# A change to a kernel

A Trainium2 kernel in Tile. Each change is traced through the code before it is run; then its result is given, and at the end why.

## The inputs

From the reference program:

~~~python
D_MODEL = 2048
BATCH = 1
SEQ = 256
DEPTH = 1
CHUNK = 64
Q_BLOCK = 128
PLE_DIM = 256
EPS = 1e-6
DN_HEADS = 8
DN_HEAD_DIM = 128
DN_WIDTH = DN_HEADS * DN_HEAD_DIM
CONV_K = 4
MLA_HEADS = 8
MLA_NOPE = 128
MLA_ROPE = 64
MLA_V = 128
KV_RANK = 512
MLA_WIDTH = MLA_HEADS * MLA_V
ROPE_BASE = 10000.0
D_FF = 4 * D_MODEL
IN_SIZES = (DN_WIDTH, DN_WIDTH, DN_WIDTH, DN_WIDTH, DN_HEADS, DN_HEADS,
            MLA_HEADS * (MLA_NOPE + MLA_ROPE), KV_RANK, MLA_ROPE, D_MODEL, D_MODEL)
D_IN = sum(IN_SIZES)
kernel_name = "hybrid_gdn_mla_parallel_block"
_drawn_inputs = setup_inputs
def setup_inputs(seed: int = 0) -> dict:
    key = jax.random.key(seed)
    ks = iter(jax.random.split(key, 40))
    f32 = jnp.float32
    def nrm(shape, fan_in):
        return jax.random.normal(next(ks), shape, f32) * (fan_in ** -0.5)
    def gain(n):
        return 1.0 + 0.02 * jax.random.normal(next(ks), (DEPTH, n), f32)
    x = jax.random.normal(next(ks), (BATCH, SEQ, D_MODEL), f32)
    p = jax.random.normal(next(ks), (DEPTH, BATCH, SEQ, PLE_DIM), f32)
    offset = jax.random.randint(next(ks), (BATCH,), 0, 4096, dtype=jnp.int32)
    positions = offset[:, None] + jnp.arange(SEQ, dtype=jnp.int32)[None, :]
    dt = jnp.exp(jax.random.uniform(next(ks), (DEPTH, DN_HEADS), f32,
                                    minval=math.log(1e-3), maxval=math.log(0.1)))
    dt_bias = dt + jnp.log(-jnp.expm1(-dt))
    a_log = jnp.log(jax.random.uniform(next(ks), (DEPTH, DN_HEADS), f32, minval=1.0, maxval=16.0))
    return {
        "x": x,
        "p": p,
        "positions": positions,
        "mix_norm": gain(D_MODEL),
        "w_in": nrm((DEPTH, D_MODEL, D_IN), D_MODEL),
        "conv_w": nrm((DEPTH, CONV_K, 3 * DN_WIDTH), CONV_K),
        "dt_bias": dt_bias,
        "a_log": a_log,
        "dn_out_norm": gain(DN_HEAD_DIM),
        "ckv_norm": gain(KV_RANK),
        "w_kv_up": nrm((DEPTH, KV_RANK, MLA_HEADS * (MLA_NOPE + MLA_V)), KV_RANK),
        "q_nope_norm": gain(MLA_NOPE),
        "q_rope_norm": gain(MLA_ROPE),
        "k_nope_norm": gain(MLA_NOPE),
        "k_rope_norm": gain(MLA_ROPE),
        "w_branch_a": nrm((DEPTH, DN_WIDTH, D_MODEL), DN_WIDTH),
        "w_branch_b": nrm((DEPTH, MLA_WIDTH, D_MODEL), MLA_WIDTH),
        "w_out": nrm((DEPTH, D_MODEL, D_MODEL), D_MODEL),
        "mlp_norm": gain(D_MODEL),
        "w_mlp_up": nrm((DEPTH, D_MODEL, D_FF), D_MODEL),
        "w_mlp_down": nrm((DEPTH, D_FF, D_MODEL), D_FF),
        "ple_norm": gain(D_MODEL),
        "w_ple_gate": nrm((DEPTH, D_MODEL, D_MODEL), D_MODEL),
        "w_ple": nrm((DEPTH, PLE_DIM, D_MODEL), PLE_DIM),
    }
def setup_inputs(seed=0):
    import zlib
    import numpy as np
    out = dict(_drawn_inputs(seed))
    spreads = {}
    factors = {'mix_norm': 4.806,
     'dn_out_norm': 21.584,
     'ckv_norm': 31.628,
     'q_nope_norm': 30.144,
     'q_rope_norm': 49.169,
     'k_nope_norm': 30.826,
     'k_rope_norm': 45.279,
     'mlp_norm': 13.577,
     'ple_norm': 200.0,
     'w_ple_gate': 23.128,
     'p': 8.0,
     'w_ple': 8.0}
    for name, (base, spread) in spreads.items():
        noise = np.random.default_rng([zlib.crc32(name.encode()), seed]).standard_normal(out[name].shape)
        drawn = base * np.exp(spread * noise) if base else spread * noise
        out[name] = __import__('jax').numpy.asarray(drawn.astype(out[name].dtype))
    for name, factor in factors.items():
        out[name] = (out[name] * factor).astype(out[name].dtype)
    return out
~~~

## The kernel

This version passes the check below. Parts that the changes do not touch are left out, as marked.

~~~python
from contextlib import ExitStack
import numpy as np
import concourse.bass as bass
import concourse.tile as tile
from concourse import mybir
from concourse._compat import with_exitstack
F32 = mybir.dt.float32
F32R = mybir.dt.float32r
I32 = mybir.dt.int32
AF = mybir.ActivationFunctionType
ALU = mybir.AluOpType
AX = mybir.AxisListType
PSUM = bass.MemoryType.PSUM
P = 128
T = 256
NT = 2
D = 2048
KD = D // P
EPS = 1e-6
HD = 128
NH = 8
ROPE = 64
QW = 192
SCALE = float(QW) ** -0.5
BIG = 1.0e30
C_K = 1024
C_V = 2048
C_Z = 3072
C_B = 4096
C_MQ = 4112
C_CKV = 5648
C_KR = 6160
C_GA = 6224
C_GB = 8272
BASE = 32
LEVELS = (32, 64)
STRIP = 8
NPIECE = 5
NSPIN = 10
SKEW = 64
PAD = 80
def _round12(v):
    m, e = np.frexp(v)
    return np.ldexp(np.round(m * 4096.0) / 4096.0, e)
# ... lines 45 to 47 left out
    cols, at, n = [], {}, 0
    def put(name, a):
        nonlocal n
        a = np.broadcast_to(np.asarray(a, np.float32), (P, a.shape[-1]))
        at[name] = (n, n + a.shape[-1])
        n += a.shape[-1]
        cols.append(a)
# ... lines 55 to 61 left out
        same = row // (2 * b) == col // (2 * b)
# ... lines 63 to 70 left out
    half = ROPE // 2
# ... lines 72 to 74 left out
    for _ in range(NPIECE):
# ... lines 76 to 80 left out
CST, AT = _constants()
ROWS = (("mlp_norm", 16), ("ple_norm", 16), ("ckv_norm", 4),
        ("dn_out_norm", 1), ("q_nope_norm", 1), ("k_nope_norm", 1))
GCOL, NROWS = {}, 0
# ... lines 85 to 87 left out
P_CONV = NROWS
P_HW = P_CONV + 96
P_RG = P_HW + 16
P_POS = P_RG + 2 * ROPE
NPAR = P_POS + NT
XG = 2 * T
def _parameters(v):
    by_p = lambda a: np.ascontiguousarray(np.asarray(a, np.float32).reshape(-1, P).T)
    every = lambda a: np.broadcast_to(np.asarray(a, np.float32).reshape(1, -1), (P, a.size))
    cols = [by_p(v[name][0]) for name, _ in ROWS]
    cols.append(by_p(v["conv_w"][0]))
    cols += [every(v["a_log"][0]), every(v["dt_bias"][0]), every(v["q_rope_norm"][0]), every(v["k_rope_norm"][0])]
    pos = np.ascontiguousarray(np.asarray(v["positions"][0], np.int32).reshape(NT, P).T)
    cols.append(pos.view(np.float32))
    return np.ascontiguousarray(np.concatenate(cols, axis=1))
def _by_feature(a, nk):
    return np.ascontiguousarray(np.asarray(a, np.float32).T.reshape(nk, P, T).transpose(1, 0, 2))
def _packed_weights(steps, v):
    out = []
    for srcs, k in steps:
        out.append(np.concatenate([v[name][0][r0 + k * P : r0 + (k + 2) * P, c0 : c0 + n].reshape(2, P, n)
                                   for name, r0, c0, n in srcs], axis=2).transpose(1, 0, 2).reshape(-1))
    return np.ascontiguousarray(np.concatenate(out), np.float32)
class InOrder:
    def __init__(self, tc, engine):
        self.tc, self.engine, self.on = tc, engine, True
    def __getattr__(self, name):
        f = getattr(self.engine, name)
        def call(*args, **kwargs):
            i = f(*args, **kwargs)
            return self.tc.keep_in_program_order(i) if self.on else i
        return call
@with_exitstack
def hybrid_block(ctx: ExitStack, tc: tile.TileContext, a, dbg=None):
# ... lines 122 to 125 left out
    PLAN = a["plan"]
    cpool = ctx.enter_context(tc.tile_pool(name="cpool", bufs=1))
    wpool = ctx.enter_context(tc.tile_pool(name="wpool", bufs=1))
    lpool = ctx.enter_context(tc.tile_pool(name="lpool", bufs=1))
    tiny = ctx.enter_context(tc.tile_pool(name="tiny", bufs=2))
    dpool = ctx.enter_context(tc.tile_pool(name="dpool", bufs=2, space=bass.MemoryType.DRAM))
    psA = ctx.enter_context(tc.tile_pool(name="psA", bufs=4, space=PSUM))
    psB = ctx.enter_context(tc.tile_pool(name="psB", bufs=4, space=PSUM))
    RAW_BUFS, SPLIT_BUFS, AHEAD, BIG_BUFS, EARLY, CARRY = 5, 4, 3, 23, 8, 15
    def big(name, dt=F32, shape=(P, 1024)):
        return lpool.tile(list(shape), dt, tag="b4", name=name, bufs=BIG_BUFS)
    def bank(name):
        return psB.tile([P, 512], F32, tag="ms", name=name)
    def acc(name):
        return psA.tile([P, 512], F32, tag="mm", name=name)
    def small(n, name, dt=F32):
        return tiny.tile([P, n], dt, tag=f"t{name}", name=name, bufs=1 if n == 64 else 2)
    def dump(name, ap):
        if name in dbg:
            nc.sync.dma_start(dbg[name], ap)
    def load_x(n, eng):
        t = big(f"x{n}", shape=(P, NT, 512))
        eng.dma_start(t, x[:, n * 512 : (n + 1) * 512].rearrange("(b p) d -> p b d", p=P))
        return t
# ... lines 150 to 153 left out
    def load_xT(j):
        if x_quad[j // 2] is None:
            x_quad[j // 2] = big(f"xT{j // 2}", shape=(P, 4, T))
        x_pair[j] = x_quad[j // 2][:, 2 * (j % 2) : 2 * (j % 2) + 2, :]
        nc.sync.dma_start(x_pair[j], a["xT"][:, 2 * j : 2 * j + 2, :])
    cst = cpool.tile([P, CST.shape[1]], F32, name="cst")
    par = cpool.tile([P, NPAR], F32, name="par")
    warm = cpool.tile([P, 2], F32, name="warm")
# ... lines 162 to 165 left out
    ones = cpool.tile([P, 2], F32, name="ones")
    nc.gpsimd.memset(ones, 1.0)
    idle = bank("idle")
    for _ in range(NSPIN):
        pe.matmul(idle, spin[:, :P].bitcast(F32R), spin.bitcast(F32R), start=True, stop=True)
    def C(name):
        lo, hi = AT[name]
        return cst[:, lo:hi]
    ident = C("ident")
# ... lines 175 to 178 left out
    def load_rest():
        tc.keep_in_program_order(nc.sync.dma_start(par, a["par"]))
        yield
        tc.keep_in_program_order(nc.sync.dma_start(cst, a["cst"]))
        yield
    def gain(name, k=0):
        if name == "mix_norm":
            return first_x[:, XG + k : XG + k + 1]
        c = GCOL[name] + k
        return par[:, c : c + 1]
    def rsqrt(src, n, mul, add, name, post=None, both=False):
        v = small(n, f"{name}v")
        dve.tensor_scalar(v, src, float(mul), float(add), ALU.mult, ALU.add)
# ... lines 192 to 206 left out
        return (y, v) if both else y
    def split(hi, lo, src):
        act.copy(hi, src)
        dve.tensor_tensor(lo, src, hi.bitcast(F32), ALU.subtract)
    class Acts:
        def __init__(self, name, nk, pool=None):
            self.name, self.pool = name, pool
            self.tiles = [None] * (nk // 2)
            self.ready = set()
        def alloc(self, n):
            t = (self.pool or big)(f"{self.name}{n}", F32R, (P, 2, 2, T))
            self.tiles[n] = t
            return t[:, :, 0, :], t[:, :, 1, :]
        def both(self, k):
            return self.tiles[k // 2][:, k % 2].rearrange("p a t -> p (a t)")
        def at(self, k, part, tb):
            return self.tiles[k // 2][:, k % 2, part, tb * P : (tb + 1) * P]
        def fill(self, k0, src, scales=None):
            yield
            for j in range(src.shape[2] // (2 * P)):
# ... lines 227 to 238 left out
                else:
                    for k in range(2):
                        act.activation(hi[:, k, :], tp[:, k, :], AF.Copy, scale=scales[2 * j + k])
                    for k in range(2):
                        dve.scalar_tensor_tensor(lo[:, k, :], tp[:, k, :], scales[2 * j + k],
                                                 hi[:, k, :].bitcast(F32), ALU.mult, ALU.subtract)
                self.ready.update((k0 + 2 * j, k0 + 2 * j + 1))
                if j % 2 or 2 * j + 2 >= src.shape[2] // P:
                    yield
        def carry(self, k0):
            return Carry(self, k0)
    class Carry:
        def __init__(self, acts, k0, name=None):
            self.acts, self.k0, self.name = acts, k0, name or f"{acts.name}{k0}_"
            self.sq = big(f"sq_{self.name}", shape=(P, NT, 4, P))
            self.there = dpool.tile([NT, P, 4, P], F32, tag="there_sq", name=f"out_{self.name}")
        def turn(self, tb, src):
            tc.keep_in_program_order(
                nc.vector.transpose(self.sq[:, tb].rearrange("p j (k c) -> p k j c", k=4),
                                    src.rearrange("p (k j c) -> p k j c", k=4, j=4)))
            nc.gpsimd.dma_start(self.there[tb], self.sq[:, tb])
        def moved(self):
            land = big(f"land_{self.name}", shape=(P, 4 * NT, 4, 32))
            for j in range(4):
                nc.gpsimd.dma_start(land[32 * j : 32 * j + 32].rearrange("p q k c -> p q (k c)"),
                                    self.there[:, :, j, :].rearrange("b (i r) x -> r (b i) x", i=4))
            return land
        def fetch(self, scales=None):
            return self.landed(self.moved(), scales, clock[0] + CARRY)
        def landed(self, land, scales, due):
            acts, k0 = self.acts, self.k0
            while clock[0] < due:
# ... lines 271 to 288 left out
    class Lane:
        def __init__(self):
            self.work, self.last, self.gap = [], -9, 2
        def add(self, *gens):
            self.work.extend(gens)
        def step(self):
            while self.work:
                try:
                    return next(self.work[0]) is not False
                except StopIteration:
                    self.work.pop(0)
            return False
    lanes = [Lane() for _ in range(4)]
    L_MLA, L_CONV, L_SOLVE, L_TURN = lanes
    clock = [0, 0]
    def weave(force=False):
        clock[0] += 1
        for i in range(len(lanes)):
            n = (clock[1] + i) % len(lanes)
            if (force or clock[0] - lanes[n].last >= lanes[n].gap) and lanes[n].step():
                lanes[n].last = clock[0]
                clock[1] = n + 1
                return True
        return False
    def until(cond):
        stuck = 0
        while not cond():
            stuck = 0 if weave(True) else stuck + 1
            if stuck > 40:
                raise RuntimeError("side work cannot go on")
    class Group:
        room = None
        def __init__(self, acts, w, c0, n, nk, evac, before=None, w2=None, turned=None, r0=0):
            self.acts, self.n, self.nk, self.srcs = acts, n, nk, w2 or [(w, r0, c0, n)]
            self.evac, self.before, self.turned = evac, before, turned
            self.mate, self.mated, self.ps = None, False, None
        def pair(self, other, room=None):
            self.mate, other.mated, other.room = other, True, room
    def stream(groups):
# ... lines 328 to 340 left out
        def load(i):
            n = steps[i][0].n
            t = wpool.tile([P, 2, 512], F32, tag="raw", name=f"raw{i}", bufs=RAW_BUFS)
            src = a["weights"][offs[i] : offs[i] + 2 * P * n].rearrange("(p k n) -> p k n", p=P, k=2)
            if i == 0:
                for k in range(2):
                    nc.sync.dma_start(t[:, k, :n], src[:, k, :])
            else:
                nc.sync.dma_start(t[:, :, :n], src)
            raws[i] = t
        def cut(i):
            n = steps[i][0].n
            t = raws.pop(i)[:, :, :n]
            hi = wpool.tile([P, 2, 512], F32R, tag="whi", name=f"whi{i}", bufs=SPLIT_BUFS)
            room = wpool.tile([P, 1024 + 2 * SKEW], F32R, tag="wlo", name=f"wlo{i}", bufs=SPLIT_BUFS)
# ... lines 356 to 378 left out
        for i, (g, k0) in enumerate(steps):
# ... lines 380 to 432 left out
    def squares(src, dst, name):
        junk = tiny.tile([P, 512], F32, tag="junk", name=f"junk_{name}", bufs=1)
        act.activation(junk, src, AF.Square, accum_out=dst)
    def total_rsqrt(ss, name):
        tot = small(NT, f"{name}t")
        dve.tensor_reduce(tot, ss, AX.X, ALU.add)
        return rsqrt(tot, NT, 1.0 / D, EPS, name)
    hT = Acts("hT", KD)
    rx = cpool.tile([P, NT], F32, name="rx")
    rxc = [rx[:, tb : tb + 1] for tb in range(NT)]
    done = set()
    def scaled(j, k):
        hi, lo = hT.alloc(j) if k == 0 else (hT.tiles[j][:, :, 0, :], hT.tiles[j][:, :, 1, :])
        act.activation(hi[:, k, :], x_pair[j][:, k, :], AF.Copy, scale=gain("mix_norm", 2 * j + k))
        dve.scalar_tensor_tensor(lo[:, k, :], x_pair[j][:, k, :], gain("mix_norm", 2 * j + k),
                                 hi[:, k, :].bitcast(F32), ALU.mult, ALU.subtract)
# ... lines 449 to 475 left out
        for tb in range(NT):
# ... lines 477 to 480 left out
        act.on = dve.on = False
# ... lines 482 to 484 left out
    mpool = mix.enter_context(tc.tile_pool(name="mpool", bufs=1))
    def mid(name, dt=F32, shape=(P, 512), tag="b2", bufs=16):
        return mpool.tile(list(shape), dt, tag=tag, name=name, bufs=bufs)
    trig = cpool.tile([P, 2, NT, 32], F32, name="trig")
    def rotary_tables():
# ... lines 490 to 492 left out
        for tb in range(NT):
# ... lines 494 to 514 left out
        for i, off in enumerate((0.25, 0.0)):
# ... lines 516 to 523 left out
            yield
    def rope(dst, src, tb, nh, name):
        cos = trig[:, 0, tb, :].unsqueeze(1).to_broadcast([P, nh, 32])
        sin = trig[:, 1, tb, :].unsqueeze(1).to_broadcast([P, nh, 32])
        x1, x2 = src[:, :, 0:32], src[:, :, 32:64]
        t1 = mid(f"rt1{name}", shape=(P, nh, 32), tag="ropet", bufs=4)
        t2 = mid(f"rt2{name}", shape=(P, nh, 32), tag="ropet", bufs=4)
        dve.tensor_tensor(t1, x1, cos, ALU.mult)
        dve.tensor_tensor(t2, x2, sin, ALU.mult)
        dve.tensor_tensor(dst[:, :, 0:32], t1, t2, ALU.subtract)
        t3 = mid(f"rt3{name}", shape=(P, nh, 32), tag="ropet", bufs=4)
        t4 = mid(f"rt4{name}", shape=(P, nh, 32), tag="ropet", bufs=4)
        dve.tensor_tensor(t3, x2, cos, ALU.mult)
        dve.tensor_tensor(t4, x1, sin, ALU.mult)
        dve.tensor_tensor(dst[:, :, 32:64], t3, t4, ALU.add)
    cT = Acts("cT", 4)
    krT = cpool.tile([P, T], F32, name="krT")
    nc.gpsimd.memset(krT[ROPE:, :], 0.0)
    ab = cpool.tile([P, NT, 16], F32, name="ab")
    mla = {"kr": False, "ob": 0, "qn": [None] * 4, "qr": [None] * 4, "kn": [None] * 4, "v": [None] * 4}
    def evac_ckv(ps):
        t = big("ckv", shape=(P, NT, 512))
        for tb in range(NT):
            act.activation(t[:, tb, :], ps[tb], AF.Copy, scale=rxc[tb])
        def work():
            ss = small(NT, "ckvs")
            for tb in range(NT):
                squares(t[:, tb, :], ss[:, tb : tb + 1], f"ckv{tb}")
            yield
            r = rsqrt(ss, NT, 1.0 / 512, EPS, "rckv")
            for tb in range(NT):
                dve.tensor_scalar(t[:, tb, :], t[:, tb, :], r[:, tb : tb + 1], None, ALU.mult)
            yield
            yield from cT.fill(0, t, [gain("ckv_norm", k) for k in range(4)])
        L_MLA.add(work())
    def evac_first(ps):
        kr = mid("kr", shape=(P, NT, ROPE), tag="kr", bufs=2)
        for tb in range(NT):
            dve.tensor_scalar(ab[:, tb, :], ps[tb][:, 0:16], rxc[tb], None, ALU.mult)
            dve.tensor_scalar(kr[:, tb, :], ps[tb][:, 400:464], rxc[tb], None, ALU.mult)
        def work():
            yield from rotary_tables()
            ss = small(NT, "krs")
            for tb in range(NT):
                squares_n(kr[:, tb, :], ss[:, tb : tb + 1], ROPE, f"kr{tb}")
            r = rsqrt(ss, NT, 1.0 / ROPE, EPS, "rkr")
            yield
            kd = mid("krd", shape=(P, NT, ROPE), tag="krd", bufs=1)
            for tb in range(NT):
                dve.scalar_tensor_tensor(kr[:, tb, :], kr[:, tb, :], r[:, tb : tb + 1],
                                               rg[:, 1, :], ALU.mult, ALU.mult)
                rope(kd[:, tb, :].unsqueeze(1), kr[:, tb, :].unsqueeze(1), tb, 1, f"k{tb}")
            yield
            yield
            tp = bank("tp_kr")
            for tb in range(NT):
                pe.transpose(tp[:ROPE, tb * P : (tb + 1) * P], kd[:, tb, :], ident)
            dve.tensor_copy(krT[:ROPE, :], tp[:ROPE, :T])
            mla["kr"] = True
            yield
        L_MLA.add(work())
        L_CONV.add(gates())
        evac_mq(0, [p_[:, 16:400] for p_ in ps])
    def squares_n(src, dst, n, name):
        junk = tiny.tile([P, 512], F32, tag="junk", name=f"junk_{name}", bufs=1)
        act.activation(junk[:, :n], src, AF.Square, accum_out=dst)
    def evac_mq(g, ps):
        q = big(f"mq{g}", shape=(P, NT, 2, QW))
        for tb in range(NT):
            act.activation(q[:, tb].rearrange("p a b -> p (a b)"), ps[tb], AF.Copy, scale=rxc[tb])
        def work():
            ss = small(8, "mqs")
            for tb in range(NT):
                for e in range(2):
                    squares_n(q[:, tb, e, 0:HD], ss[:, 2 * tb + e : 2 * tb + e + 1], HD, f"qn{g}{tb}{e}")
                    squares_n(q[:, tb, e, HD:QW], ss[:, 4 + 2 * tb + e : 5 + 2 * tb + e], ROPE, f"qr{g}{tb}{e}")
                yield
            rn = rsqrt(ss[:, 0:4], 4, 1.0 / HD, EPS, "rqn")
            rr = rsqrt(ss[:, 4:8], 4, 1.0 / ROPE, EPS, "rqr")
            yield
            rot = mid(f"rot{g}", shape=(P, NT, 2, ROPE), tag="rot", bufs=2)
            for tb in range(NT):
                dve.tensor_tensor(q[:, tb, :, 0:HD], q[:, tb, :, 0:HD],
                                        rn[:, 2 * tb : 2 * tb + 2].unsqueeze(2).to_broadcast([P, 2, HD]), ALU.mult)
                dve.tensor_tensor(q[:, tb, :, HD:QW], q[:, tb, :, HD:QW],
                                        rr[:, 2 * tb : 2 * tb + 2].unsqueeze(2).to_broadcast([P, 2, ROPE]), ALU.mult)
                dve.tensor_tensor(q[:, tb, :, HD:QW], q[:, tb, :, HD:QW],
                                        rg[:, 0, :].unsqueeze(1).to_broadcast([P, 2, ROPE]), ALU.mult)
                rope(rot[:, tb], q[:, tb, :, HD:QW], tb, 2, f"q{g}{tb}")
                yield
            tn, tr = bank(f"tp_qn{g}"), bank(f"tp_qr{g}")
            for tb in range(NT):
                for e in range(2):
                    pe.transpose(tn[:, e * T + tb * P : e * T + (tb + 1) * P], q[:, tb, e, 0:HD], ident)
                    pe.transpose(tr[:ROPE, e * T + tb * P : e * T + (tb + 1) * P], rot[:, tb, e, :], ident)
            mla["qn"][g] = mid(f"qnT{g}")
            act.activation(mla["qn"][g], tn, AF.Copy, scale=gain("q_nope_norm"))
            mla["qr"][g] = mid(f"qrT{g}")
            nc.gpsimd.memset(mla["qr"][g][ROPE:, :], 0.0)
            dve.tensor_copy(mla["qr"][g][:ROPE, :], tr[:ROPE, :])
            yield
        L_MLA.add(work())
    obT = Acts("obT", 8)
    def evac_kv(g, ps):
        kn = mid(f"kn{g}", shape=(P, NT, 2, HD))
        v = mid(f"vb{g}", shape=(P, NT, 2, HD))
        mla["v"][g] = v
        ss = small(4, "kns")
        for tb in range(NT):
            pv = ps[tb].rearrange("p (h c d) -> p h c d", h=2, c=2)
            dve.tensor_copy(kn[:, tb], pv[:, :, 0, :])
            act.copy(v[:, tb], pv[:, :, 1, :])
        def work():
            for tb in range(NT):
                for e in range(2):
                    squares_n(kn[:, tb, e, :], ss[:, 2 * tb + e : 2 * tb + e + 1], HD, f"kn{g}{tb}{e}")
            r = rsqrt(ss, 4, 1.0 / HD, EPS, "rkn")
            yield
            dve.tensor_tensor(kn.rearrange("p a b c -> p (a b) c"), kn.rearrange("p a b c -> p (a b) c"),
                                    r.unsqueeze(2).to_broadcast([P, 4, HD]), ALU.mult)
            yield
            yield
            tn = bank(f"tp_kn{g}")
            for tb in range(NT):
                for e in range(2):
                    pe.transpose(tn[:, e * T + tb * P : e * T + (tb + 1) * P], kn[:, tb, e, :], ident)
            mla["kn"][g] = mid(f"knT{g}")
            act.activation(mla["kn"][g], tn, AF.Copy, scale=gain("k_nope_norm"))
            yield
            while not mla["kr"]:
                yield False
            yield from attention(g)
        L_MLA.add(work())
    def attention(g):
        qn, qr, kn, v = (mla[c][g] for c in ("qn", "qr", "kn", "v"))
        prs, sums = [], []
        for qb in range(NT):
            nk = (qb + 1) * P
            sc = bank(f"sc{g}{qb}").rearrange("p (e k) -> p e k", e=2)
            for e in range(2):
                qs = slice(e * T + qb * P, e * T + (qb + 1) * P)
                pe.matmul(sc[:, e, :nk], qn[:, qs], kn[:, e * T : e * T + nk], start=True, stop=False)
                pe.matmul(sc[:, e, :nk], qr[:, qs], krT[:, :nk], start=False, stop=True)
            diag = sc[:, :, qb * P : (qb + 1) * P]
            dve.tensor_tensor(diag, diag, C("blk").unsqueeze(1).to_broadcast([P, 2, P]), ALU.add)
            mx = small(2, "smx")
            dve.tensor_reduce(mx, sc[:, :, :nk], AX.X, ALU.max)
            nm = small(2, "snm")
            dve.tensor_scalar(nm, mx, -SCALE, None, ALU.mult)
            pr = mid(f"pr{g}{qb}", shape=(P, 2, T))
            sm = small(2, "ssm")
            for e in range(2):
                act.activation(pr[:, e, :nk], sc[:, e, :nk], AF.Exp, bias=nm[:, e : e + 1], scale=SCALE,
                                     accum_out=sm[:, e : e + 1])
            prs.append(pr)
            sums.append(sm)
        yield
        for qb in range(NT):
            nk, pr = (qb + 1) * P, prs[qb]
            rs = small(2, "srs")
            dve.reciprocal(rs, sums[qb])
            for e in range(2):
                dve.tensor_scalar(pr[:, e, :nk], pr[:, e, :nk], rs[:, e : e + 1], None, ALU.mult)
        yield
        yield
        pt0 = mid(f"pt0{g}", shape=(P, 2, T))
        pt1 = mid(f"pt1{g}", shape=(P, 2, P), tag="b1", bufs=2)
        pA, pB = bank(f"ptA{g}"), bank(f"ptB{g}")
        for e in range(2):
            for qb in range(NT):
                pe.transpose(pA[:, e * T + qb * P : e * T + (qb + 1) * P], prs[qb][:, e, 0:P], ident)
            pe.transpose(pB[:, e * P : (e + 1) * P], prs[1][:, e, P:T], ident)
        act.copy(pt0.rearrange("p a b -> p (a b)"), pA)
        dve.tensor_copy(pt1.rearrange("p a b -> p (a b)"), pB[:, :T])
        yield
        ov = bank(f"ov{g}")
        for e in range(2):
            pe.matmul(ov[:, e * T : (e + 1) * T], v[:, 0, e, :], pt0[:, e, :], start=True, stop=False)
            pe.matmul(ov[:, e * T + P : (e + 1) * T], v[:, 1, e, :], pt1[:, e, :], start=False, stop=True)
        split(*obT.alloc(g), ov.rearrange("p (e t) -> p e t", e=2))
        obT.ready.update((2 * g, 2 * g + 1))
        mla["ob"] += 1
        yield
    beta = cpool.tile([P, NT, NH], F32, name="beta")
    gate = cpool.tile([P, NT, NH], F32, name="gate")
    gmid_room = cpool.tile([P, 32], F32, name="gmid")
    nc.gpsimd.memset(gmid_room[:, NT * NH :], 0.0)
    gmid = gmid_room[:, : NT * NH].rearrange("p (b h) -> p b h", b=NT)
    gmid_there = dpool.tile([NT, NH, P], F32, tag="gmid", name="gmid_there", bufs=1)
    efrom = cpool.tile([P, NT, NH], F32, name="efrom")
    eto = cpool.tile([P, NT, NH], F32, name="eto")
    def gates():
# ... lines 716 to 756 left out
        yield
    gdn = [dict() for _ in range(2)]
    def evac_conv(kind, half, ps):
        ev = big(f"ev{kind}{half}", shape=(P, NT, 512))
        for tb in range(NT):
            act.activation(ev[:, tb, :], ps[tb], AF.Copy, scale=rxc[tb])
        L_TURN.add(send(kind, half, ev))
    def send(kind, half, ev):
        yield
        way = Carry(None, 0, f"cv{kind}{half}")
        for tb in range(NT):
            way.turn(tb, ev[:, tb, :])
        L_CONV.add(conv(kind, half, way.moved(), clock[0] + CARRY))
        yield
    def conv(kind, half, land, due):
        while clock[0] < due:
            yield False
        acc3, acc1 = big(f"cv{kind}{half}", shape=(P, 3, 320)), mid(f"cw{kind}{half}")
        dve.memset(acc3[:, :, T : T + 4], 0.0)
        dve.memset(acc1[:, T : T + 4], 0.0)
        accs = [acc3[:, h, :] for h in range(3)] + [acc1]
        chunks = lambda t: t.rearrange("p (q c) -> p q c", c=32)
        for h in range(4):
            ct = "qkv".index(kind) * 8 + half * 4 + h
            w = lambda s: convw[:, (3 - s) * 24 + ct : (3 - s) * 24 + ct + 1]
            act.on = dve.on = True
            act.activation(chunks(accs[h][:, 0:T]), land[:, :, h, :], AF.Copy, scale=w(0))
            for s in (1, 2, 3):
                out = chunks(accs[h][:, s : s + T])
                dve.scalar_tensor_tensor(out, land[:, :, h, :], w(s), out, ALU.mult, ALU.add)
            act.on = dve.on = False
            yield
        y = land.rearrange("p q k c -> p (q k c)").rearrange("p (a t) -> p a t", a=4)
        act.activation(y[:, 0:3, :], acc3[:, :, 0:T], AF.Silu)
        act.activation(y[:, 3, :], acc1[:, 0:T], AF.Silu)
        yield
        yield
        g = gdn[half]
        if kind in "qk":
            g[kind + "T"] = y
        if kind in "kv":
            tm = big(f"tm{kind}{half}", shape=(P, NT, 4, HD))
        ss = small(8, f"l2{kind}")
        for tb in range(NT):
            tp = bank(f"tp_tm{kind}{half}{tb}")
            for h in range(4):
                pe.transpose(tp[:, h * P : (h + 1) * P], y[:, h, tb * P : (tb + 1) * P], ident)
            if kind == "k":
                act.copy(tm[:, tb].rearrange("p a b -> p (a b)"), tp)
            if kind == "v":
                dve.tensor_tensor(tm[:, tb], v4(tp), per_head(g["norm"][:, tb]), ALU.mult)
            if kind in "qk":
                for h in range(4):
                    squares_n(tp[:, h * P : (h + 1) * P], ss[:, tb * 4 + h : tb * 4 + h + 1], HD, f"{kind}{half}{tb}{h}")
        yield
        if kind in "qk":
            flat = lambda t: t.rearrange("p a b -> p (a b)")
            if kind == "q":
                r = rsqrt(ss, 8, 1.0, EPS, "l2", post=HD**-0.5)
                rq = mid(f"rq{half}", shape=(P, NT, 4), tag="rq", bufs=2)
                dve.tensor_copy(flat(rq), r)
                g["rq"] = rq
            else:
                r, n2 = rsqrt(ss, 8, 1.0, EPS, "l2", both=True)
                kf = mid(f"kf{half}", shape=(P, 2, NT, 4), tag="kf", bufs=2)
                dve.tensor_tensor(flat(kf[:, 0]), r, n2, ALU.mult)
                dve.tensor_tensor(flat(kf[:, 1]), r, r, ALU.mult)
                dve.tensor_tensor(kf[:, 1], kf[:, 1], beta[:, :, half * 4 : half * 4 + 4], ALU.mult)
                g["norm"], g["by"] = kf[:, 0], kf[:, 1]
            yield
        if kind in "kv":
            g[kind] = tm
    def heads(ap, tb, half):
        return ap[:, tb, half * 4 : half * 4 + 4]
    def per_head(ap4):
        return ap4.unsqueeze(2).to_broadcast([P, 4, P])
    v4 = lambda t: t.rearrange("p (h d) -> p h d", h=4)
    def inverse(half):
        g = gdn[half]
        kT, qT = g["kT"], g["qT"]
        ats, dts = [], []
        for tb in range(NT):
# ... lines 839 to 848 left out
        for tb in range(NT):
# ... lines 850 to 868 left out
        def mask(name):
            return C(name).unsqueeze(1).to_broadcast([P, 4, P])
        def packed(name, tb, b):
            return mid(f"{name}{half}{tb}_{b}", shape=(P, 4, b), tag=name if name == "xx" else f"{name}{b}", bufs=2)
        nb, ns = P // BASE, BASE // STRIP
        nblk = NT * 4 * nb
        there = dpool.tile([NT, 4, nb, BASE, BASE], F32, tag="there", name=f"there{half}")
        back = dpool.tile([NT, 4, nb, BASE, BASE], F32, tag="back", name=f"back{half}")
        for tb in range(NT):
            for n in range(nb):
                ns_ = slice(n * BASE, (n + 1) * BASE)
                nc.gpsimd.dma_start(there[tb, :, n].rearrange("h j i -> j h i"), v4(ats[tb])[ns_, :, ns_])
        room = big(f"blk{half}", shape=(P, BASE * BASE))
        flip = big(f"flip{half}", shape=(P, BASE, BASE))
        work = big(f"strip{half}", shape=(P, 2, STRIP, BASE))
        sol, prod = work[:, 0], work[:, 1]
        for c in range(ns):
            nc.gpsimd.dma_start(room[c * nblk : (c + 1) * nblk], there.rearrange("b h n j i -> (b h n) (j i)"))
        unit = C("unit").rearrange("p (c j) -> p c j", j=BASE)
        act.copy(prod, unit)
        act.copy(sol[:, :, 0:1], unit[:, :, 0:1])
        for _ in range(5):
            yield
        tc.keep_in_program_order(
            act.activation(flip, room.rearrange("p (j i) -> p i j", i=BASE), AF.Copy, scale=-1.0))
        yield
        for i in range(1, BASE):
            dve.on = True
            dve.tensor_tensor(prod[:, :, :i], flip[:, i : i + 1, :i].to_broadcast([P, STRIP, i]), sol[:, :, :i], ALU.mult)
            dve.tensor_reduce(sol[:, :, i : i + 1].rearrange("p c o -> p (c o)"), prod[:, :, : i + 1], AX.X, ALU.add)
            dve.on = False
            if i % (3 if half else 2) == 0:
                yield
# ... lines 902 to 906 left out
        for tb in range(NT):
            nc.gpsimd.dma_start(turned[tb], back[tb].rearrange("h n c j -> (n c) h j"))
        inv_t, off, full, xx, cols = [None] * NT, [None] * NT, [None] * NT, [None] * NT, [None] * NT
        def masked(b):
            for tb in range(NT):
                off[tb] = mid(f"n{half}{tb}_{b}")
                dve.tensor_tensor(v4(off[tb]), v4(ats[tb]), mask(f"lv{b}"), ALU.mult)
        masked(BASE)
        for _ in range(9):
            yield
        for tb in range(NT):
# ... lines 918 to 972 left out
    def recur(half):
        g = gdn[half]
        kT, qT, k, v = g["kT"], g["qT"], g["k"], g["v"]
# ... lines 976 to 978 left out
        for tb in range(NT):
# ... lines 980 to 983 left out
            else:
# ... lines 985 to 998 left out
                yield
            ps = bank(f"vn{half}{tb}")
            for h in range(4):
                hs = slice(h * P, (h + 1) * P)
                pe.matmul(ps[:, hs], g["inv_t", tb][:, hs], r[:, hs], start=True, stop=True)
            vn = mid(f"vn{half}{tb}")
            dve.tensor_tensor(v4(vn), v4(ps), per_head(g["by"][:, tb]), ALU.mult)
            if tb == 0:
                kd = mid(f"kd{half}")
                dve.tensor_tensor(v4(kd), k[:, 0], per_head(heads(eto, 0, half)), ALU.mult)
            yield
            if tb == 0:
                ps = bank(f"st{half}")
                for h in range(4):
                    hs = slice(h * P, (h + 1) * P)
                    pe.matmul(ps[:, hs], kd[:, hs], vn[:, hs], start=True, stop=True)
                state = mid(f"st{half}")
                act.copy(state, ps)
            ps = bank(f"oo{half}{tb}")
            for h in range(4):
                hs = slice(h * P, (h + 1) * P)
# ... lines 1020 to 1026 left out
    def evac_z(half, ps):
        z = big(f"z{half}", shape=(P, NT, 512))
        for tb in range(NT):
            act.activation(z[:, tb, :], ps[tb], AF.Silu, scale=rxc[tb])
        L_SOLVE.add(gated(half, z))
# ... lines 1032 to 1036 left out
        for tb in range(NT):
# ... lines 1038 to 1042 left out
        way = oaT.carry(4 * half)
        for tb in range(NT):
# ... lines 1045 to 1050 left out
    def evac_gate(store, name, n, ps):
        s = big(f"{name}{n}", shape=(P, NT, 512))
        for tb in range(NT):
            act.activation(s[:, tb, :], ps[tb], AF.Sigmoid, scale=rxc[tb])
        store[n] = s
    def evac_bb(n, ps):
        for tb in range(NT):
            dve.tensor_tensor(yb[n][:, tb, :], ps[tb], yb[n][:, tb, :], ALU.mult)
    def evac_ba(n, ps):
        way = yT.carry(4 * n)
        for tb in range(NT):
            dve.tensor_tensor(ga[n][:, tb, :], ps[tb], ga[n][:, tb, :], ALU.mult)
            dve.tensor_tensor(yb[n][:, tb, :], yb[n][:, tb, :], ga[n][:, tb, :], ALU.add)
            way.turn(tb, yb[n][:, tb, :])
        L_TURN.add(way.fetch())
    state = {}
    def enter_mlp():
        mix.close()
        state["pool"] = ctx.enter_context(tc.tile_pool(name="upool", bufs=1))
        gap = state["pool"].tile([P, PAD], F32, tag="gap", name="gap", bufs=1)
        nc.gpsimd.memset(gap[:, 0:1], 0.0)
    def apart(name, dt, shape):
        return state["pool"].tile(list(shape), dt, tag="n4", name=name, bufs=8)
    nT = Acts("nT", KD, apart)
    ss1 = cpool.tile([P, NT, 4], F32, name="ss1")
    r1sq = cpool.tile([P, NT], F32, name="r1sq")
    xs = [None] * 4
    def reload_x():
        enter_mlp()
        for n in range(4):
            xs[n] = load_x(n, nc.sync)
    def residual(n, ps, acts, ss, name, norm, scale=None):
        way = acts and acts.carry(4 * n)
        for tb in range(NT):
# ... lines 1085 to 1094 left out
    def evac_wo(n, ps):
        residual(n, ps, nT, ss1, "n", "mlp_norm")
        if n == 3:
            r1 = total_rsqrt(ss1, "r1")
            dve.tensor_tensor(r1sq, r1, r1, ALU.mult)
    w_in, wa, wb, wo, wkv = "w_in", "w_branch_a", "w_branch_b", "w_out", "w_kv_up"
    def decays(half):
        gdn[half]["dt"] = [mid(f"dt{half}{tb}") for tb in range(NT)]
        for tb in range(NT):
            row = gmid_there[tb, half * 4 : half * 4 + 4].rearrange("h p -> (h p)")
            nc.gpsimd.dma_start(gdn[half]["dt"][tb], row.unsqueeze(0).to_broadcast([P, 512]))
    def solve(half):
        while mla["ob"] < 3:
            yield False
        if half == 0:
            decays(0)
        while mla["ob"] < 4 or not all(c in gdn[half] for c in ("qT", "kT", "k", "v", "rq")):
            yield False
        yield from inverse(half)
        if half == 0:
            decays(1)
        yield from recur(half)
    def evac_v(half, ps):
        evac_conv("v", half, ps)
        L_SOLVE.add(solve(half))
    groups = [
        Group(hT, w_in, C_B, 464, KD, evac_first, w2=[(w_in, 0, C_B, 400), (w_in, 0, C_KR, 64)]),
        Group(hT, w_in, C_CKV, 512, KD, evac_ckv),
# ... lines 1123 to 1128 left out
    for g in (2, 3):
        groups.append(Group(cT, wkv, 512 * g, 512, 4, bind(evac_kv, g)))
    def conv_group(kind, half):
        evac = bind(evac_v, half) if kind == "v" else bind(evac_conv, kind, half)
        return Group(hT, w_in, {"q": 0, "k": C_K, "v": C_V}[kind] + 512 * half, 512, KD, evac)
    def branch(n):
        return [
            Group(hT, w_in, C_GB + 512 * n, 512, KD, bind(evac_gate, yb, "gb", n)),
            Group(obT, wb, 512 * n, 512, 8, bind(evac_bb, n)),
        ]
    groups += [conv_group(kind, 0) for kind in "kqv"]
    groups += [conv_group(kind, 1) for kind in "kqv"]
    for n in (0, 1, 2, 3):
        groups += branch(n)
    for half in range(2):
        groups.append(Group(hT, w_in, C_Z + 512 * half, 512, KD, bind(evac_z, half)))
    for n in range(4):
        groups.append(Group(hT, w_in, C_GA + 512 * n, 512, KD, bind(evac_gate, ga, "ga", n)))
    for n in range(4):
        groups.append(Group(oaT, wa, 512 * n, 512, 8, bind(evac_ba, n)))
    for n in range(4):
        groups.append(Group(yT, wo, 512 * n, 512, KD, bind(evac_wo, n), before=reload_x if n == 0 else None))
# ... lines 1151 to 1153 left out
    def piece(name):
        return state["pool"].tile([P, T], F32, tag="u1", name=name, bufs=6)
    def evac_up(c, n, ps):
        for b in range(4):
            if b % 2 == 0:
                hi, lo = uT[c].alloc(2 * n + b // 2)
            z = piece(f"z{c}{n}{b}")
            act.copy(z, ps[b][:, T:])
            dve.tensor_tensor(z, ps[b][:, :T], z, ALU.add)
            u = piece(f"u{c}{n}{b}")
            dve.scalar_tensor_tensor(u, z, 0.0, z, ALU.max, ALU.mult)
            split(hi[:, b % 2, :], lo[:, b % 2, :], u)
        uT[c].ready.update(range(4 * n, 4 * n + 4))
    gT = Acts("gT", KD)
    ss2 = cpool.tile([P, NT, 4], F32, name="ss2")
    r2 = cpool.tile([P, NT], F32, name="r2")
    r2c = [r2[:, tb : tb + 1] for tb in range(NT)]
    def evac_down(c, n, ps):
        if c < 3:
            residual(n, ps, None, None, "", None, r1sq)
            return
        residual(n, ps, gT, ss2, "g", "ple_norm", r1sq)
        if n == 3:
            dve.tensor_copy(r2, total_rsqrt(ss2, "r2"))
    pT = Acts("pT", 2)
    pw = [None] * 4
    def load_p():
        t = big("pt", shape=(P, 2, T))
        nc.sync.dma_start(t, a["pT"])
        yield
        yield
        split(*pT.alloc(0), t)
        pT.ready.update((0, 1))
        yield
    def evac_pw(n, ps):
        t = big(f"pw{n}", shape=(P, NT, 512))
        for tb in range(NT):
            act.copy(t[:, tb, :], ps[tb])
        pw[n] = t
    def evac_ple(n, c0, width, ps, blocks=range(NT)):
        s = big(f"sg{n}_{c0}", shape=(P, NT, 512))[:, :, :width]
        cs = slice(c0, c0 + width)
        for tb in blocks:
            act.activation(s[:, tb, :], ps[tb], AF.Sigmoid, scale=r2c[tb])
            dve.tensor_tensor(s[:, tb, :], s[:, tb, :], pw[n][:, tb, cs], ALU.mult)
            dve.tensor_tensor(s[:, tb, :], s[:, tb, :], xs[n][:, tb, cs], ALU.add)
            eng = nc.scalar if tb == 0 else nc.sync
            eng.dma_start(out[tb * P : (tb + 1) * P, n * 512 + c0 : n * 512 + c0 + width], s[:, tb, :])
    def up(c):
        for n in range(4):
            groups.append(Group(nT, wu, c * 2048 + n * 512, 512, KD, bind(evac_up, c, n),
                                turned=(acc, bank)[n % 2]))
    def down(c):
        for n in range(4):
            before = (lambda: L_MLA.add(load_p())) if c == 3 and n == 0 else None
            groups.append(Group(uT[c], wd, 512 * n, 512, KD, bind(evac_down, c, n), before=before, r0=c * 2048))
# ... lines 1210 to 1221 left out
        for c0, width in ((0, 512),) if n < 3 else ((0, 256), (256, 256)):
# ... lines 1223 to 1225 left out
def kernel(**inputs):
# ... lines 1227 to 1243 left out
    for name, m in arrays.items():
        aps[name] = nc.dram_tensor(f"in_{name}", m.shape, F32, kind="ExternalInput").ap()
    aps["weights"] = nc.dram_tensor("in_weights", (nw,), F32, kind="ExternalInput").ap()
    aps["out"] = nc.dram_tensor("out", (T, D), F32, kind="ExternalOutput").ap()
# ... lines 1248 to 1254 left out
~~~

## The check

Each version is built for the chip and then run in the instruction-level simulator with its race detector on. The run must end, and the outputs must be finite and agree with the reference within bounds. A version can fail by a data race, a semaphore race, a deadlock, NaN or inf, wrong values, a read of memory that it has not written, or a refusal by the build. The simulator fills memory that was never written with NaN and refuses most reads of bytes that still belong to an earlier tile. Tile gives a tile its slot at its first write; tiles of one tag take their slots in the order in which the code first writes them, while other ready work may be reordered; a deadlock over slots is found when the kernel is built.

## Change 1, to the kernel above

~~~diff
--- before.py
+++ after.py
@@ -131,7 +131,7 @@
     dpool = ctx.enter_context(tc.tile_pool(name="dpool", bufs=2, space=bass.MemoryType.DRAM))
     psA = ctx.enter_context(tc.tile_pool(name="psA", bufs=4, space=PSUM))
     psB = ctx.enter_context(tc.tile_pool(name="psB", bufs=4, space=PSUM))
-    RAW_BUFS, SPLIT_BUFS, AHEAD, BIG_BUFS, EARLY, CARRY = 5, 4, 3, 23, 8, 15
+    RAW_BUFS, SPLIT_BUFS, AHEAD, BIG_BUFS, EARLY, CARRY, QUERIES = 5, 4, 3, 21, 8, 15, 15
     def big(name, dt=F32, shape=(P, 1024)):
         return lpool.tile(list(shape), dt, tag="b4", name=name, bufs=BIG_BUFS)
     def bank(name):
@@ -248,15 +248,16 @@
         def carry(self, k0):
             return Carry(self, k0)
     class Carry:
-        def __init__(self, acts, k0, name=None):
+        def __init__(self, acts, k0, name=None, room=None):
             self.acts, self.k0, self.name = acts, k0, name or f"{acts.name}{k0}_"
-            self.sq = big(f"sq_{self.name}", shape=(P, NT, 4, P))
+            self.sq = room or big(f"sq_{self.name}", shape=(P, NT, 4, P))
             self.there = dpool.tile([NT, P, 4, P], F32, tag="there_sq", name=f"out_{self.name}")
         def turn(self, tb, src):
+            sq = self.sq[tb] if isinstance(self.sq, list) else self.sq[:, tb]
             tc.keep_in_program_order(
-                nc.vector.transpose(self.sq[:, tb].rearrange("p j (k c) -> p k j c", k=4),
+                nc.vector.transpose(sq.rearrange("p j (k c) -> p k j c", k=4),
                                     src.rearrange("p (k j c) -> p k j c", k=4, j=4)))
-            nc.gpsimd.dma_start(self.there[tb], self.sq[:, tb])
+            nc.gpsimd.dma_start(self.there[tb], sq)
         def moved(self):
             land = big(f"land_{self.name}", shape=(P, 4 * NT, 4, 32))
             for j in range(4):
@@ -587,6 +588,36 @@
     def squares_n(src, dst, n, name):
         junk = tiny.tile([P, 512], F32, tag="junk", name=f"junk_{name}", bufs=1)
         act.activation(junk[:, :n], src, AF.Square, accum_out=dst)
+    def queries(g, q, rot):
+        sq = big(f"sq_q{g}", shape=(P, NT, 6, 64))
+        there = dpool.tile([NT, P, 6, 64], F32, tag="there_q", name=f"out_q{g}")
+        for tb in range(NT):
+            for c0, nj, src in ((0, 4, q[:, tb, :, 0:HD]), (4, 2, rot[:, tb])):
+                tc.keep_in_program_order(
+                    nc.vector.transpose(sq[:, tb, c0 : c0 + nj].rearrange("p j (e c) -> p e j c", e=2),
+                                        src.rearrange("p e (j c) -> p e j c", c=32)))
+            nc.gpsimd.dma_start(there[tb], sq[:, tb])
+        land, qr = mid(f"land_q{g}", shape=(P, 4 * NT, 2, 32)), mid(f"qrT{g}")
+        nc.gpsimd.memset(qr[ROPE:, :], 0.0)
+        for j in range(4):
+            nc.gpsimd.dma_start(land[32 * j : 32 * j + 32].rearrange("p q e c -> p q (e c)"),
+                                there[:, :, j, :].rearrange("b (i r) x -> r (b i) x", i=4))
+        for j in range(2):
+            for e in range(2):
+                nc.gpsimd.dma_start(qr[32 * j : 32 * j + 32, e * T : (e + 1) * T].rearrange("p (q c) -> p q c", c=32),
+                                    there[:, :, 4 + j, 32 * e : 32 * e + 32].rearrange("b (i r) c -> r (b i) c", i=4))
+        L_TURN.add(queries_landed(g, land, qr, clock[0] + QUERIES))
+        yield
+    def queries_landed(g, land, qr, due):
+        while clock[0] < due:
+            yield False
+        qn = mid(f"qnT{g}")
+        for e in range(2):
+            tc.keep_in_program_order(
+                act.activation(qn[:, e * T : (e + 1) * T].rearrange("p (q c) -> p q c", c=32), land[:, :, e, :],
+                               AF.Copy, scale=gain("q_nope_norm")))
+        mla["qn"][g], mla["qr"][g] = qn, qr
+        yield
     def evac_mq(g, ps):
         q = big(f"mq{g}", shape=(P, NT, 2, QW))
         for tb in range(NT):
@@ -611,17 +642,7 @@
                                         rg[:, 0, :].unsqueeze(1).to_broadcast([P, 2, ROPE]), ALU.mult)
                 rope(rot[:, tb], q[:, tb, :, HD:QW], tb, 2, f"q{g}{tb}")
                 yield
-            tn, tr = bank(f"tp_qn{g}"), bank(f"tp_qr{g}")
-            for tb in range(NT):
-                for e in range(2):
-                    pe.transpose(tn[:, e * T + tb * P : e * T + (tb + 1) * P], q[:, tb, e, 0:HD], ident)
-                    pe.transpose(tr[:ROPE, e * T + tb * P : e * T + (tb + 1) * P], rot[:, tb, e, :], ident)
-            mla["qn"][g] = mid(f"qnT{g}")
-            act.activation(mla["qn"][g], tn, AF.Copy, scale=gain("q_nope_norm"))
-            mla["qr"][g] = mid(f"qrT{g}")
-            nc.gpsimd.memset(mla["qr"][g][ROPE:, :], 0.0)
-            dve.tensor_copy(mla["qr"][g][:ROPE, :], tr[:ROPE, :])
-            yield
+            yield from queries(g, q, rot)
         L_MLA.add(work())
     obT = Acts("obT", 8)
     def evac_kv(g, ps):
@@ -650,7 +671,7 @@
             mla["kn"][g] = mid(f"knT{g}")
             act.activation(mla["kn"][g], tn, AF.Copy, scale=gain("k_nope_norm"))
             yield
-            while not mla["kr"]:
+            while not (mla["kr"] and mla["qn"][g] is not None):
                 yield False
             yield from attention(g)
         L_MLA.add(work())
@@ -763,7 +784,8 @@
         L_TURN.add(send(kind, half, ev))
     def send(kind, half, ev):
         yield
-        way = Carry(None, 0, f"cv{kind}{half}")
+        room = [mid(f"sq_cv{kind}1{tb}", shape=(P, 4, P)) for tb in range(NT)] if half else None
+        way = Carry(None, 0, f"cv{kind}{half}", room)
         for tb in range(NT):
             way.turn(tb, ev[:, tb, :])
         L_CONV.add(conv(kind, half, way.moved(), clock[0] + CARRY))
@@ -771,40 +793,39 @@
     def conv(kind, half, land, due):
         while clock[0] < due:
             yield False
-        acc3, acc1 = big(f"cv{kind}{half}", shape=(P, 3, 320)), mid(f"cw{kind}{half}")
-        dve.memset(acc3[:, :, T : T + 4], 0.0)
-        dve.memset(acc1[:, T : T + 4], 0.0)
-        accs = [acc3[:, h, :] for h in range(3)] + [acc1]
+        acc = mpool.tile([P, 4, T + 4], F32, tag="acc", name=f"cv{kind}{half}", bufs=2)
+        nc.gpsimd.memset(acc[:, :, T:], 0.0)
         chunks = lambda t: t.rearrange("p (q c) -> p q c", c=32)
         for h in range(4):
             ct = "qkv".index(kind) * 8 + half * 4 + h
             w = lambda s: convw[:, (3 - s) * 24 + ct : (3 - s) * 24 + ct + 1]
             act.on = dve.on = True
-            act.activation(chunks(accs[h][:, 0:T]), land[:, :, h, :], AF.Copy, scale=w(0))
+            act.activation(chunks(acc[:, h, 0:T]), land[:, :, h, :], AF.Copy, scale=w(0))
             for s in (1, 2, 3):
-                out = chunks(accs[h][:, s : s + T])
+                out = chunks(acc[:, h, s : s + T])
                 dve.scalar_tensor_tensor(out, land[:, :, h, :], w(s), out, ALU.mult, ALU.add)
             act.on = dve.on = False
             yield
         y = land.rearrange("p q k c -> p (q k c)").rearrange("p (a t) -> p a t", a=4)
-        act.activation(y[:, 0:3, :], acc3[:, :, 0:T], AF.Silu)
-        act.activation(y[:, 3, :], acc1[:, 0:T], AF.Silu)
+        act.activation(y, acc[:, :, 0:T], AF.Silu)
         yield
         yield
         g = gdn[half]
         if kind in "qk":
             g[kind + "T"] = y
-        if kind in "kv":
-            tm = big(f"tm{kind}{half}", shape=(P, NT, 4, HD))
+        if kind == "k":
+            g["k"] = mid(f"tmk{half}")
+        if kind == "v":
+            g["v"] = big(f"tmv{half}", shape=(P, NT, 4, HD))
         ss = small(8, f"l2{kind}")
         for tb in range(NT):
             tp = bank(f"tp_tm{kind}{half}{tb}")
             for h in range(4):
                 pe.transpose(tp[:, h * P : (h + 1) * P], y[:, h, tb * P : (tb + 1) * P], ident)
-            if kind == "k":
-                act.copy(tm[:, tb].rearrange("p a b -> p (a b)"), tp)
+            if kind == "k" and tb == 0:
+                act.copy(g["k"], tp)
             if kind == "v":
-                dve.tensor_tensor(tm[:, tb], v4(tp), per_head(g["norm"][:, tb]), ALU.mult)
+                dve.tensor_tensor(g["v"][:, tb], v4(tp), per_head(g["norm"][:, tb]), ALU.mult)
             if kind in "qk":
                 for h in range(4):
                     squares_n(tp[:, h * P : (h + 1) * P], ss[:, tb * 4 + h : tb * 4 + h + 1], HD, f"{kind}{half}{tb}{h}")
@@ -824,8 +845,7 @@
                 dve.tensor_tensor(kf[:, 1], kf[:, 1], beta[:, :, half * 4 : half * 4 + 4], ALU.mult)
                 g["norm"], g["by"] = kf[:, 0], kf[:, 1]
             yield
-        if kind in "kv":
-            g[kind] = tm
+        g["made", kind] = True
     def heads(ap, tb, half):
         return ap[:, tb, half * 4 : half * 4 + 4]
     def per_head(ap4):
@@ -880,14 +900,14 @@
                 nc.gpsimd.dma_start(there[tb, :, n].rearrange("h j i -> j h i"), v4(ats[tb])[ns_, :, ns_])
         room = big(f"blk{half}", shape=(P, BASE * BASE))
         flip = big(f"flip{half}", shape=(P, BASE, BASE))
-        work = big(f"strip{half}", shape=(P, 2, STRIP, BASE))
+        work = mid(f"strip{half}", shape=(P, 2, STRIP, BASE))
         sol, prod = work[:, 0], work[:, 1]
         for c in range(ns):
             nc.gpsimd.dma_start(room[c * nblk : (c + 1) * nblk], there.rearrange("b h n j i -> (b h n) (j i)"))
         unit = C("unit").rearrange("p (c j) -> p c j", j=BASE)
         act.copy(prod, unit)
         act.copy(sol[:, :, 0:1], unit[:, :, 0:1])
-        for _ in range(5):
+        for _ in range(7):
             yield
         tc.keep_in_program_order(
             act.activation(flip, room.rearrange("p (j i) -> p i j", i=BASE), AF.Copy, scale=-1.0))
@@ -1005,7 +1025,7 @@
             dve.tensor_tensor(v4(vn), v4(ps), per_head(g["by"][:, tb]), ALU.mult)
             if tb == 0:
                 kd = mid(f"kd{half}")
-                dve.tensor_tensor(v4(kd), k[:, 0], per_head(heads(eto, 0, half)), ALU.mult)
+                dve.tensor_tensor(v4(kd), v4(k), per_head(heads(eto, 0, half)), ALU.mult)
             yield
             if tb == 0:
                 ps = bank(f"st{half}")
@@ -1108,7 +1128,7 @@
             yield False
         if half == 0:
             decays(0)
-        while mla["ob"] < 4 or not all(c in gdn[half] for c in ("qT", "kT", "k", "v", "rq")):
+        while mla["ob"] < 4 or not all(c in gdn[half] for c in (("made", "k"), ("made", "q"), ("made", "v"))):
             yield False
         yield from inverse(half)
         if half == 0:
@@ -1137,8 +1157,12 @@
             Group(obT, wb, 512 * n, 512, 8, bind(evac_bb, n)),
         ]
     groups += [conv_group(kind, 0) for kind in "kqv"]
-    groups += [conv_group(kind, 1) for kind in "kqv"]
-    for n in (0, 1, 2, 3):
+    groups += branch(0)
+    groups.append(conv_group("k", 1))
+    groups.append(conv_group("q", 1))
+    groups += branch(1)
+    groups.append(conv_group("v", 1))
+    for n in (2, 3):
         groups += branch(n)
     for half in range(2):
         groups.append(Group(hT, w_in, C_Z + 512 * half, 512, KD, bind(evac_z, half)))
~~~

### Trace

1. Hunks in order.
- `BIG_BUFS` 23 → 21 (tag `b4`, 4 KiB per slot); new `QUERIES` = 15.
- `Carry` takes `room`; `turn` picks `self.sq[tb]` from a list.
- New `queries`, `queries_landed`: `sq_q` (`b4`), DRAM tag `there_q`, `land_q`, `qrT`, `qnT` (`b2`).
- `evac_mq`: PE transposes and banks `tp_qn`, `tp_qr` removed.
- `evac_kv`: also holds until `mla["qn"][g]` is set.
- `send`: half 1 stages in two `b2` tiles.
- `conv`: one `acc` tile, new tag, 2 bufs, GpSimd memset; `g["k"]` is a `b2` tile of block 0 only; flag `("made", kind)`.
- `inverse`: `strip` moves to `b2`; 5 → 7 yields.
- `recur`: `v4(k)`. `solve`: new flags. Group order: branches 0 and 1 interleaved with half 1.

2. The query transposes. For the nope part, `src.rearrange("p e (j c) -> p e j c", c=32)` is [128, 2, 4, 32]; the output `sq[:, tb, 0:4]` as `p e j c` is [128, 2, 4, 32]. For `rot[:, tb]` both sides are [128, 2, 2, 32], into columns 4..5. All 6 × 64 columns of `sq[:, tb]` are written before `dma_start(there[tb], sq[:, tb])`. Both operands are in SBUF on VectorE. The Trainium skill, VectorE: DVE Perf Modes, states that this transpose acts on 32×32 blocks only. So `sq[32i+r, tb, j, 32e+c]` = q of token tb·128+32i+c, head e, dim 32j+r.

3. Does the return DMA complete the transpose? `there[:, :, j, :].rearrange("b (i r) x -> r (b i) x", i=4)` is [32, 8, 64], written to `land[32j:32j+32]`. `(b i)` merges: stride of i is 32·384 = 12288, of b 128·384 = 49152 = 4·12288. Partition 32j+r holds dim 32j+r; q = 4b+i gives token 32q+c. `qn[:, e*T:(e+1)*T]` as `p q c` receives `land[:, :, e, :]`, column e·256+token, which is what `qs = slice(e * T + qb * P, ...)` reads. The gain is per partition, and partition is dim. For `qr`: j = 0, 1 fill partitions 0..63, e = 0, 1 fill columns 0..511, and `memset(qr[ROPE:, :], 0.0)` fills 64..127. The memset and the DMAs touch disjoint partitions. The SBUF sides step partitions in dim 0 only. The layout agrees.

4. Removed block: who now orders `qn`, `qr` before `attention`? They are set together in `queries_landed`, and `while not (mla["kr"] and mla["qn"][g] is not None)` holds the trace until then. `weave(True)` advances `clock[0]`; the 15 ticks lie below the `stuck > 40` limit. `there_q` is a DRAM tag, used for g = 0..3; a tile is done after its own six DMAs, which need `land` and `qr` slots in `b2` (step 9).

5. `room`: `room or big(...)` takes the list for half 1 and `big` for `None`. Each [128, 4, 128] tile is 2048 B, the `b2` size, and has the shape of the former `self.sq[:, tb]`. `moved` reads only `self.there`.

6. `conv` accumulator. The local `acc` shadows the PSUM helper only inside `conv`, which calls `bank`. Columns 256..259 are zeroed; the Copy writes 0..255; taps s = 1, 2, 3 read and write 1..256, 2..257, 3..258. Every read column is written first, and the memset-to-VectorE edge is an access on one tile, which Tile tracks. Silu reads [128, 4, 256] into `y` of the same shape. Could the GpSimd memset block the queue? The third `conv` memset needs the slot freed by the first `conv`'s Silu; `L_CONV` runs generators one after another, so that Silu and the DMAs of its `land` are traced earlier. No cycle arises from this tag alone.

7. Space. `lpool` loses 2 × 4096 = 8192 B; `acc` adds 2 × 4 × 260 × 4 = 8320 B to `mpool`. Net +128 B per partition in the mix phase, −8192 B afterwards. `strip` is 2·8·32·4 = 2048 B and `land_q` 8·2·32·4 = 2048 B, so `b2` does not grow. The total cannot be formed; `_constants` is partly left out.

8. `k` and the flags. `act.copy(g["k"], tp)` writes all 512 columns at tb = 0; the printed reader is `v4(k)` under `if tb == 0`, equal to the former `k[:, 0]`. Lines 976 to 998 of `recur` are left out. `g["k"]`, `g["v"]` now appear before they are filled, so `solve` tests `("made", ...)`, set on the last line of `conv`, after `g["rq"]`, `g["norm"]`, `g["by"]`. `g["norm"]` is read by conv v; sends are added k, q, v in both halves and the lanes keep that order.

9. Slots of `b2` (16). During attention, among others: `qn`, `qr` for up to four g (8), plus `land_q` briefly, `kn`, `vb`, `knT`, two `pr`, `pt0`; `land_q` frees after its two copies. The kv group order, lines 1123 to 1128, is left out. During the solve: `cw` leaves; `tmk0`, `tmk1`, `strip` and two `sq_cv` tiles enter. The `sq_cv` pair frees after its own DMAs. With `dt` (2 per half), `off` and the tiles of the left-out parts of `inverse`, the printed ones stay under 16, and the peak cannot be counted.

10. Slots of `b4` (21). Entering: `sq_q`, short-lived. Leaving: `acc3`, `tmk` (2), `strip`, three `sq_cv` of half 1. Held while branch 0 runs: `hT` 8, `obT` 4, lands k0, q0, `tmv0`, `yb0` = 16, plus `blk`, `flip` = 18, plus `ev`, land of k1 = 20. By v1: `hT` 8, `obT` 4, `yb0`, `yb1`, kT1, qT1 = 16, `ev` and land v1 = 18, and half 0's kT0, qT0, `tmv0` until `recur(0)` ends = 21. `ev` v1 frees after its transposes into `b2` rooms, which need no `b4` slot, so `tmv1` can take it. If `blk0` or `flip0` were still live, the request would stall until `inverse(0)` advances, a deadlock only if that work stands behind it in program order. This depends on the weave ticks of `stream`, left out.

11. Earlier branches. `branch(0)` needs `obT.ready`, filled by `attention` on `L_MLA`, which depends on no conv group. `evac_bb` reads `yb[n]`, stored by the gate group just before it.

12. Weighing. No printed line gives a certain fault. The possible ones, in order: a slot deadlock on `b4` at 21 or `b2` at 16, found at build; a space refusal from +128 B; an unseen use of `k`. The riskiest new access is the DRAM round trip into `qr` and `land`, closed by the index match in step 3 and by the `mla["qn"][g] is not None` guard. The `b4` count reaches 21 without a shown excess. The version is expected to pass.

Verdict before the run: it passes the check (chance of passing: 62 in 100).

### Result

The version passed the check.

## Why change 1 passed

A near version deadlocked:

~~~text
DeadlockException: Deadlock detected!
Tile sq_cvq1_3449 (needed by I-3451, InstStreamTranspose from kernel.py::257) is waiting for a slot of tag 'b4' of pool 'lpool' (bufs=21); all of that tag's slots are held by evq1_3416, flip0_3159, gb0_2738, hT0_140, hT1_149, hT2_158, hT3_188, hT4_212, hT5_235, hT6_258, hT7_281, land_cvk0_1984, land_cvk1_3268, land_cvq0_2387, obT0_1839, obT1_2397, obT2_2782, obT3_2993, strip0_3160, tmk0_2468, tmv0_3030.
Tile ps112_0_3811 (needed by I-3813, InstMatmult from kernel.py::413) is waiting for a slot of tag 'mm' of pool 'psA' (bufs=4); all of that tag's slots are held by ps100_0_3431, ps100_1_3432, ps108_0_3691, ps108_1_3692.
[cut]
~~~

From that version to this one (the hunks that bear on the fault; 3 others are left out):

~~~diff
--- before.py
+++ after.py
@@ -249,13 +249,14 @@
             return Carry(self, k0)
     class Carry:
-        def __init__(self, acts, k0, name=None):
+        def __init__(self, acts, k0, name=None, room=None):
             self.acts, self.k0, self.name = acts, k0, name or f"{acts.name}{k0}_"
-            self.sq = big(f"sq_{self.name}", shape=(P, NT, 4, P))
+            self.sq = room or big(f"sq_{self.name}", shape=(P, NT, 4, P))
             self.there = dpool.tile([NT, P, 4, P], F32, tag="there_sq", name=f"out_{self.name}")
         def turn(self, tb, src):
+            sq = self.sq[tb] if isinstance(self.sq, list) else self.sq[:, tb]
             tc.keep_in_program_order(
-                nc.vector.transpose(self.sq[:, tb].rearrange("p j (k c) -> p k j c", k=4),
+                nc.vector.transpose(sq.rearrange("p j (k c) -> p k j c", k=4),
                                     src.rearrange("p (k j c) -> p k j c", k=4, j=4)))
-            nc.gpsimd.dma_start(self.there[tb], self.sq[:, tb])
+            nc.gpsimd.dma_start(self.there[tb], sq)
         def moved(self):
             land = big(f"land_{self.name}", shape=(P, 4 * NT, 4, 32))
@@ -784,5 +785,6 @@
     def send(kind, half, ev):
         yield
-        way = Carry(None, 0, f"cv{kind}{half}")
+        room = [mid(f"sq_cv{kind}1{tb}", shape=(P, 4, P)) for tb in range(NT)] if half else None
+        way = Carry(None, 0, f"cv{kind}{half}", room)
         for tb in range(NT):
             way.turn(tb, ev[:, tb, :])
@@ -812,6 +814,8 @@
         if kind in "qk":
             g[kind + "T"] = y
-        if kind in "kv":
-            tm = big(f"tm{kind}{half}", shape=(P, NT, 4, HD))
+        if kind == "k":
+            g["k"] = mid(f"tmk{half}")
+        if kind == "v":
+            g["v"] = big(f"tmv{half}", shape=(P, NT, 4, HD))
         ss = small(8, f"l2{kind}")
         for tb in range(NT):
@@ -819,8 +823,8 @@
             for h in range(4):
                 pe.transpose(tp[:, h * P : (h + 1) * P], y[:, h, tb * P : (tb + 1) * P], ident)
-            if kind == "k":
-                act.copy(tm[:, tb].rearrange("p a b -> p (a b)"), tp)
+            if kind == "k" and tb == 0:
+                act.copy(g["k"], tp)
             if kind == "v":
-                dve.tensor_tensor(tm[:, tb], v4(tp), per_head(g["norm"][:, tb]), ALU.mult)
+                dve.tensor_tensor(g["v"][:, tb], v4(tp), per_head(g["norm"][:, tb]), ALU.mult)
             if kind in "qk":
                 for h in range(4):
@@ -898,5 +901,5 @@
         room = big(f"blk{half}", shape=(P, BASE * BASE))
         flip = big(f"flip{half}", shape=(P, BASE, BASE))
-        work = big(f"strip{half}", shape=(P, 2, STRIP, BASE))
+        work = mid(f"strip{half}", shape=(P, 2, STRIP, BASE))
         sol, prod = work[:, 0], work[:, 1]
         for c in range(ns):
~~~

The weakest place is tag `b4`, cut to 21 slots while `branch(0)` now runs before the half 1 conv groups. The rule comes from the check and the message: a tile takes its slot at its first write, and a slot deadlock is found at build, so no program results.

In the near version `sq_cvq1_3449` waited on 21 holders: 8 `hT`, 4 `obT`, 3 `land_cv`, `evq1`, `flip0`, `gb0`, `strip0`, `tmk0`, `tmv0`. `evq1` frees only after the waiting transpose. That transpose is under `keep_in_program_order`, so the ordered VectorE loop of `inverse`, which reads `flip` and the strip, likely stood behind it. The `mm` wait is likely a consequence.

Three lines remove this. `room = [mid(f"sq_cv{kind}1{tb}", shape=(P, 4, P)) for tb in range(NT)] if half else None` makes the transpose ask `b2`, not `b4`. `work = mid(f"strip{half}", shape=(P, 2, STRIP, BASE))` and `g["k"] = mid(f"tmk{half}")` take `strip0` and `tmk0` out, so that holder list shrinks to 19. Each new tile is 2048 B, the `b2` size; `tmk` fits because `if kind == "k" and tb == 0` keeps one block. Which line alone suffices: not run.

The earlier kernel had these tiles in `b4`, protected by 23 slots and by `gb0` arriving after all conv groups. The pass settles nothing about the chip.

The trace in hindsight. Step 10 decided it: it listed the tiles leaving `b4` and saw that the transposes into `b2` rooms need no `b4` slot. It counted at branch 0, with the `ev` and land of k1 added, and at v1, not at q1, where the near version stopped.

Step 4 is false in "its own six DMAs": `there` is read by eight DMAs, four into `land` and four into `qr`.

Steps 7, 8, 9 and 10 rested on left-out lines (`_constants`, `recur`, the kv group order, `stream`). The result settles their doubts for this build: no slot deadlock on `b4` at 21 or `b2` at 16, no refusal from the extra 128 B, and no left-out read of `k` that breaks on its new shape.

To carry over. When a change lowers a tag's `bufs` or moves groups earlier, list that tag's live tiles at each first write of a new tile, above all where the writing instruction is kept in program order and its own input holds a slot of the same tag.
